# A change to a kernel

A Trainium2 kernel in raw Bass. Each change is traced through the code before it is run; then its result is given, and at the end why.

## The inputs

From the reference program:

~~~python
D_MODEL = 1024
BATCH = 1
SEQ = 512
DEPTH = 1
HEAD_DIM = 64
A_HEADS = D_MODEL // (2 * HEAD_DIM)
A_KV_HEADS = max(1, A_HEADS // 4)
A_WINDOW = 128
B_HEADS = D_MODEL // (2 * HEAD_DIM)
B_PATTERNS = ((128, 1), (512, 4), (2048, 16))
BLOCK = 128
ROPE_THETA = 10000.0
EPS = 1e-6
NEG = -1e30
A_WIDTH = A_HEADS * HEAD_DIM
A_KV_WIDTH = A_KV_HEADS * HEAD_DIM
B_WIDTH = B_HEADS * HEAD_DIM
MIX_WIDTH = A_WIDTH + B_WIDTH
IN_SPLITS = (A_WIDTH, A_KV_WIDTH, A_KV_WIDTH, A_WIDTH, B_WIDTH, B_WIDTH, B_WIDTH, B_WIDTH)
IN_WIDTH = sum(IN_SPLITS)
DEPTH_2 = 2
GRID_W = 64
CTX_LEN = 256
D_CONV = 512
CONV_K = 31
D_SSD = 512
SSD_HEADDIM = 64
SSD_HEADS = D_SSD // SSD_HEADDIM
SSD_GROUPS = 2
SSD_STATE = 128
SSD_CONV_K = 5
SSD_CHUNK = 128
D_BC = SSD_GROUPS * SSD_STATE
D_XBC = D_SSD + 2 * D_BC
D_MIX = D_CONV + D_SSD
D_IN = 2 * D_CONV + D_SSD + D_XBC + 2 * SSD_HEADS
MOE_GROUPS = 4
MOE_PER_GROUP = 4
N_EXPERTS = MOE_GROUPS * MOE_PER_GROUP
MOE_TOPK = 2
EXPERT_FF = 256
def setup_inputs(seed=0):
    out = dict(first_inputs(seed))
    for name, value in second_inputs(seed + 1).items():
        if name != "x":
            out[name + "_2"] = value
    return out
def setup_inputs(seed=0):
    import zlib
    import numpy as np
    out = dict(_drawn_inputs(seed))
    spreads = {}
    factors = {'q_norm_a': 5.551,
     'k_norm_a': 6.275,
     'sinks_a': 8.0,
     'q_norm_b': 5.507,
     'k_norm_b': 5.838,
     'ctx_2': 3.477,
     'c_ctx_2': 3.358,
     'g_mix_2': 5.319,
     'g_ffn_2': 4.681,
     'conv_b_2': 5.504,
     'conv_ln_g_2': 8.0,
     'conv_ln_b_2': 8.0,
     'ssd_conv_b_2': 5.42,
     'd_skip_2': 200.0,
     'ssd_norm_g_2': 7.756,
     'b_router_group_2': 8.0,
     'b_router_expert_2': 8.0,
     'g_final_2': 22.812}
    for name, (base, spread) in spreads.items():
        noise = np.random.default_rng([zlib.crc32(name.encode()), seed]).standard_normal(out[name].shape)
        drawn = base * np.exp(spread * noise) if base else spread * noise
        out[name] = jnp.asarray(drawn.astype(out[name].dtype))
    for name, factor in factors.items():
        out[name] = (out[name] * factor).astype(out[name].dtype)
    return out
~~~

## The kernel

This version passes the check below. Parts that the changes do not touch are left out, as marked.

~~~python
import concourse.bass as bass
from concourse import mybir
from contextlib import ExitStack
F32 = mybir.dt.float32
ALU = mybir.AluOpType
ACT = mybir.ActivationFunctionType
AX = mybir.AxisListType
P = 128
D = 1024
KC = D // P
SEQ, CTX = 512, 256
NXT, NCT = SEQ // P, CTX // P
NT = NXT + NCT
TOK = SEQ + CTX
EPS, LN_EPS = 1e-6, 1e-5
HD = 64
# ... lines 17 to 23 left out
CK, SK = 31, 5
DC = DS = 512
SH = 8
# ... lines 27 to 31 left out
C_ID, C_LE, C_LT, C_GE, C_GT, C_ONE = (P * n for n in range(6))
# ... lines 33 to 39 left out
V_L = 24
V_LN = 40
B_QK, B_SK, B_DTB, B_AL, B_DS, B_BR, B_GF = 0, 256, 264, 296, 328, 344, 384
NB = B_GF + D
NEVER = -1 << 30
class Mark:
    def __init__(self, sem, count, loop):
        self.sem, self.count, self.loop = sem, count, loop
    def value(self):
        if self.loop is None:
            return self.count
        return self.loop.value(self.sem, self.count)
class Loop:
# ... lines 53 to 70 left out
    def ahead(self, lane, less):
        return Mark(lane.sem, -less, self)
# ... lines 73 to 76 left out
        self.loop, self.sem, self.count = loop, sem, count
# ... lines 78 to 83 left out
class Lane:
    def __init__(self, book, eng, sem, by=1):
        self.book, self.eng, self.sem, self.by, self.count = book, eng, sem, by, 0
# ... lines 87 to 89 left out
    def mark(self, inst):
        inst.then_inc(self.sem, self.by)
        loop = self.book.loop
        if loop is None:
            self.count += self.by
            return Mark(self.sem, self.count, None)
        k = self.sem.name
        loop.local[k] = loop.local.get(k, 0) + self.by
        return Mark(self.sem, loop.local[k], loop)
    def last(self):
        loop = self.book.loop
        if loop is None:
            return Mark(self.sem, self.count, None)
        return Mark(self.sem, loop.local.get(self.sem.name, 0), loop)
    def need(self, *marks):
        best = {}
        todo = list(marks)
        while todo:
            m = todo.pop(0)
            if m is None:
                continue
            if isinstance(m, (list, tuple)):
                todo = list(m) + todo
                continue
            k = (m.sem.name, id(m.loop) if m.loop is not None and m.loop.i is not None else None)
            size = m.count if k[1] else m.value()
            if k not in best or best[k][0] < size:
                best[k] = (size, m)
        for (name, in_loop), (size, m) in best.items():
            if in_loop:
                if self.seen.get((name, in_loop), NEVER) >= size:
                    continue
                self.seen[name, in_loop] = size
            else:
                if self.seen.get(name, 0) >= size or size <= 0:
                    continue
                if self.book.loop is None:
                    self.seen[name] = size
            self.eng.wait_ge(m.sem, m.value())
def stage(nc, name):
    pass
def program(nc, ins, out, known):
    book = Book(known)
    ctx = ExitStack()
    with ctx:
        def sem(name):
            return ctx.enter_context(nc.semaphore(name))
        pe = Lane(book, nc.tensor, sem("pe_done"))
        dve = Lane(book, nc.vector, sem("dve_done"))
        act = Lane(book, nc.scalar, sem("act_done"))
        pool = Lane(book, nc.gpsimd, sem("pool_done"))
        sp = nc.sync
        PE, DVE, ACTE, POOL = nc.tensor, nc.vector, nc.scalar, nc.gpsimd
        lanes = [pe, dve, act, pool]
        spl = Lane(book, nc.sync, sem("sync_done"))
# ... lines 145 to 162 left out
        def phase(name=""):
            stage(nc, name)
            marks = [x.last() for x in lanes]
            for x in lanes:
                x.need(*marks)
        sb = ctx.enter_context(nc.sbuf_tensor("arena", [P, 53200], F32))
        top = [0]
        def place(n):
            at = top[0]
            top[0] += n
            return at
        def view(at, *dims):
            n = 1
            for d in dims:
                n *= d
            v = sb[:, at:at + n]
            if len(dims) == 2:
                v = v.rearrange("p (a b) -> p a b", b=dims[1])
            elif len(dims) == 3:
                v = v.rearrange("p (a b c) -> p a b c", b=dims[1], c=dims[2])
            return v
        NSLOT = 4
        SLOT = KC * 512
        ring_at = place(NSLOT * SLOT)
        resid = view(place(NT * D), NT, D)
        const = view(place(NCONST), NCONST)
        vec = view(place(5 * P), 5 * P)
        bc = view(place(NB), NB)
        mods = view(place(LAYERS * 48 * 2), LAYERS, 48, 2)
        router = view(place(LAYERS * KC * 20), LAYERS, KC, 20)
        gate_at = place(2 * D)
        gates = view(gate_at, 2, D)
        stat_at = place(1024)
        zone = top[0]
        ident = const[:, C_ID:C_ID + P]
        ones = const[:, C_ONE:C_ONE + P]
        psum = [ctx.enter_context(nc.psum_tensor(f"psum{n}", [P, 512], F32)) for n in range(8)]
        bank_free = [None] * 8
        turn = [0]
        def bank():
            n = turn[0] % 8
            turn[0] += 1
            pe.need(bank_free[n])
            return n
        slot_full = [Lane(book, None, sem(f"slot_full{n}"), 16) for n in range(NSLOT)]
        slot_free = [None] * NSLOT
        slot_turn = [0]
        def slot_view(n, width):
            return sb[:, ring_at + n * SLOT:ring_at + n * SLOT + KC * width].rearrange("p (k n) -> p k n", n=width)
        def fetch(src, width):
            n = slot_turn[0] % NSLOT
            slot_turn[0] += 1
            spl.need(slot_free[n])
            dst = slot_view(n, width)
            return dst, slot_full[n].mark(sp.dma_start(dst, src.rearrange("(k p) n -> p k n", p=P))), n
        tok_dram = [nc.dram_tensor(f"tokens{l}", (SEQ if l == LAYERS - 1 else TOK, D), F32, kind="Internal").ap() for l in range(LAYERS)]
        out_dram = [nc.dram_tensor(f"expert_out{l}", (NE * BLOCKS[l] * P, D), F32, kind="Internal").ap() for l in range(LAYERS)]
        tok_stored = Lane(book, None, sem("tokens_stored"), 16)
# ... lines 221 to 226 left out
        def load(dst, src):
            nc.scalar.dma_start(dst, src).then_inc(s_small, 16)
# ... lines 229 to 236 left out
        for l in range(LAYERS):
            at = V_L + l * V_LN
# ... lines 239 to 245 left out
        def load_bc(at, src):
            n = src.shape[-1]
            load(bc[:, at:at + n], src.partition_broadcast(P))
        for n, name in enumerate(("q_norm_a", "k_norm_a", "q_norm_b", "k_norm_b")):
            load_bc(B_QK + n * HD, ins[name][0])
        load_bc(B_SK, ins["sinks_a"][0])
        for l in range(LAYERS):
            load_bc(B_DTB + l * 16, ins["dt_bias_2"][l].rearrange("a h -> (a h)"))
            load_bc(B_AL + l * 16, ins["a_log_2"][l].rearrange("a h -> (a h)"))
            load_bc(B_DS + l * 8, ins["d_skip_2"][l])
            load_bc(B_BR + l * 20, ins["b_router_group_2"][l])
# ... lines 257 to 263 stand in the diff
            x.need(m_small)
        nrow = [V_L + 2 * V_LN, 96, 4 * CK, 4 * CK, 80]
        b = bank()
        for g in range(4):
            m = pe.mark(PE.transpose(psum[b][:, g * P:g * P + nrow[g]], rows[0:nrow[g], g, :], ident[0:nrow[g], 0:nrow[g]]))
        b2 = bank()
        m2 = pe.mark(PE.transpose(psum[b2][:, 0:nrow[4]], rows[0:nrow[4], 4, :], ident[0:nrow[4], 0:nrow[4]]))
        dve.need(m)
        for g in range(4):
            mv = dve.mark(DVE.tensor_copy(vec[:, g * P:g * P + nrow[g]], psum[b][:, g * P:g * P + nrow[g]]))
        dve.need(m2)
        mv = dve.mark(DVE.tensor_copy(vec[:, 4 * P:4 * P + nrow[4]], psum[b2][:, 0:nrow[4]]))
        bank_free[b] = bank_free[b2] = mv
        cvec = view(stat_at, KC, 2)
        act.need(mv)
# ... lines 279 to 303 stand in the diff
                act.need(act.last())
                act.mark(ACTE.activation(scratch, src(t), ACT.Square, accum_out=stats[:, at + t:at + t + 1]))
            a, z = at + tiles[0], at + tiles[-1] + 1
            dve.need(act.last())
            m = dve.mark(DVE.tensor_scalar(stats[:, a:z], stats[:, a:z], 1.0 / width, eps, ALU.mult, ALU.add))
# ... lines 309 to 343 left out
        def tok_product(xT, t, w, width, cols=0, start=True, stop=True, kc=KC, b=None, off=0):
            if b is None:
                b = bank()
            for k in range(kc):
                i = PE.matmul(psum[b][:, off:off + width], xT[:, k, t * P:(t + 1) * P], w[:, k, cols:cols + width],
                              start=k == 0, stop=k == kc - 1)
            return b, pe.mark(i)
        z = zone
        hT = view(z, KC, SEQ); z += KC * SEQ
# ... lines 353 to 388 left out
        def rotary(b, m, kind, heads, t, dst, dup):
            n = heads * HD
            slot = unit[0] % 3
# ... lines 392 to 419 left out
            m3 = dve.mark(DVE.tensor_tensor(r3, q3, cosg[:, kind, t:t + 1, :].to_broadcast([P, heads, HD]), ALU.mult))
            dve.need(m2, m3)
            if dup:
                m3 = dve.mark(DVE.tensor_tensor(r3, r3, c3, ALU.add))
# ... lines 424 to 428 left out
            else:
                m3 = dve.mark(DVE.tensor_tensor(r3, r3, c3, ALU.add))
            reads["crs"] = m3
            turns.append((rot, slot, m3, heads, t, dst, dup))
        def turn_heads():
            rot, slot, m3, heads, t, dst, dup = turns.pop(0)
# ... lines 435 to 450 left out
        def in_piece(c0, width, use):
            w, ready, s = fetch(ins["w_in"][0][:, c0:c0 + width], width)
# ... lines 453 to 491 left out
        on = view(tmp_at, 4, HD)
# ... lines 493 to 597 left out
        def transposed(src, tiles, k_of, dst, dst_k, scale=None):
# ... lines 599 to 616 left out
        transposed(mix, list(range(NXT)), KC, mT, 0)
        phase()
        for h in range(2):
            w, ready, s = fetch(ins["w_out"][0][:, h * 512:(h + 1) * 512], 512)
            pe.need(ready)
            for t in range(NXT):
                b, m = tok_product(mT, t, w, 512)
                dve.need(m)
                r = resid[:, t, h * 512:(h + 1) * 512]
# ... lines 626 to 632 stand in the diff
            streams = [(xt, 0), (ct, 1)]
            full = [(xt, 0)] if last else streams
            vl = V_L + l * V_LN
            V_GM, V_GF, V_CB, V_LG, V_LB, V_SB, V_SN = vl, vl + 8, vl + 16, vl + 20, vl + 24, vl + 28, vl + 36
            effs = view(stat_at + 256, 2, KC, 2)
# ... lines 638 to 643 left out
            def gate_rows(g0):
                for _, which in full:
                    for h in range(2):
                        b = bank()
                        for k in range(4):
                            col = mods[:, l, g0 + 4 * h + k, which:which + 1].to_broadcast([P, P])
                            i = PE.matmul(psum[b][:, k * P:(k + 1) * P], col, ident, start=True, stop=True)
                        m = pe.mark(i)
                        act.need(m)
                        bank_free[b] = act.mark(ACTE.activation(gates[:, which, h * 512:(h + 1) * 512], psum[b][:], ACT.Copy))
            z = zone
            hT = view(z, KC, TOK); h_at = z; z += KC * TOK
            sg_at = z; sg = view(z, 4, TOK); z += 4 * TOK
# ... lines 657 to 668 stand in the diff
            xbcx = view(xp_at, KC, SEQ + SK - 1)
            xbcc = view(xp_at + KC * (SEQ + SK - 1), KC, CTX + SK - 1)
            mz = pool.mark(POOL.memset(view(vc_at, 3672), 0.0))
            mz = pool.mark(POOL.memset(view(xp_at, KC * (TOK + 2 * (SK - 1))), 0.0))
            H2 = CK // 2
            H5 = SK // 2
            def feature_piece(c0, which_streams, use, nf=4):
                w, ready, s = fetch(ins["w_in_2"][l][:, c0:c0 + 128 * nf], 128 * nf)
                pe.need(ready)
                for f in range(nf):
                    for ts, which in which_streams:
                        b = bank()
                        n = len(ts) * P
                        for k in range(KC):
                            i = PE.matmul(psum[b][:, 0:n], w[:, k, f * P:(f + 1) * P], hT[:, k, ts[0] * P:ts[0] * P + n],
                                          start=k == 0, stop=k == KC - 1)
                        m = pe.mark(i)
                        use(b, m, f, ts, which, n)
                slot_free[s] = m
            def use_sig(b, m, f, ts, which, n):
                act.need(m)
                bank_free[b] = act.mark(ACTE.activation(sg[:, f, ts[0] * P:ts[0] * P + n], psum[b][:, 0:n], ACT.Sigmoid))
            def use_u(b, m, f, ts, which, n):
                dve.need(m, mz, act.last())
                s3 = sg[:, f, ts[0] * P:ts[0] * P + n]
                p3 = psum[b][:, 0:n]
                if which == 1:
                    o = v3[:, f, H2:H2 + CTX]
                elif f < 2:
                    o = v1[:, f, :, H2:H2 + GRID_W]
                    s3 = s3.rearrange("p (r c) -> p r c", c=GRID_W)
                    p3 = p3.rearrange("p (r c) -> p r c", c=GRID_W)
# ... lines 701 to 714 stand in the diff
                for t in ts:
                    b, m = tok_product(hT, t, w, 512)
                    act.need(m)
                    bank_free[b] = act.mark(ACTE.activation(zs[:, t, :], psum[b][:], ACT.Silu))
            slot_free[s] = m
            feature_piece(1536, streams, use_xbc(0))
            if last:
                feature_piece(2048, streams, use_xbc(4), nf=2)
                feature_piece(2304, full, use_xbc(6), nf=2)
            else:
                feature_piece(2048, streams, use_xbc(4))
            w, ready, s = fetch(ins["w_in_2"][l][:, 2560:2576], 16)
            pe.need(ready)
            dt = view(stat_at + 320, NT, 16)
            dta = view(stat_at + 416, NT, 16)
            e1 = view(stat_at + 512, NT, 16)
            av = view(stat_at + 608, 16)
            b = bank()
            for t in range(NT):
                for k in range(KC):
# ... lines 735 to 740 stand in the diff
                                           bc[:, B_DTB + 16 * l:B_DTB + 16 * l + 16].unsqueeze(1).to_broadcast([P, NT, 16]), ALU.add))
            bank_free[b] = m
            act.need(m)
            m = act.mark(ACTE.activation(e1, dt, ACT.Abs))
            act.need(m)
            m = act.mark(ACTE.activation(e1, e1, ACT.Exp, scale=-1.0))
            act.need(m)
            m = act.mark(ACTE.activation(e1, e1, ACT.Ln, bias=1.0))
            ma = act.mark(ACTE.activation(av, bc[:, B_AL + 16 * l:B_AL + 16 * l + 16], ACT.Exp))
            dve.need(m)
# ... lines 751 to 773 stand in the diff
                for j in range(1, CK):
                    dve.need(m)
                    m = dve.mark(DVE.scalar_tensor_tensor(o, v1[:, c, :, j:j + GRID_W], wide(j, c), o, ALU.mult, ALU.add))
            for c in range(2):
                o = cy[:, 2 + c, 0:SEQ]
                m = dve.mark(DVE.tensor_scalar(o, v2[:, c, :], wide(H2, 2 + c), vec[:, V_CB + 2 + c:V_CB + 3 + c], ALU.mult, ALU.add))
                for d in range(1 - ROWS, ROWS):
                    if d == 0:
                        continue
# ... lines 783 to 786 left out
            if not last:
                for c in range(4):
                    o = cy[:, c, SEQ:TOK]
                    m = dve.mark(DVE.tensor_scalar(o, v3[:, c, 0:CTX], wide(0, c), vec[:, V_CB + c:V_CB + c + 1], ALU.mult, ALU.add))
# ... lines 791 to 797 stand in the diff
            for ts, which in full:
                a, n = ts[0] * P, len(ts) * P
                b = bank()
                for c in range(4):
                    i = PE.matmul(psum[b][:, 0:n], ones, cy[:, c, a:a + n], start=c == 0, stop=c == 3)
                m = pe.mark(i)
                act.need(m, dve.last())
                m = act.mark(ACTE.activation(mu[:, 0:n], psum[b][:, 0:n], ACT.Copy, scale=1.0 / DC))
                bank_free[b] = m
# ... lines 807 to 818 left out
                bank_free[b] = m
# ... lines 820 to 823 left out
                dve.need(m)
                m = dve.mark(DVE.tensor_tensor(cy[:, :, a:a + n], cy[:, :, a:a + n],
                                               rs[:, 0:n].unsqueeze(1).to_broadcast([P, 4, n]), ALU.mult))
                act.need(m)
# ... lines 828 to 865 stand in the diff
                              dta[:, :, 8 * d:8 * d + 8], start=True, stop=True)
            i = PE.matmul(psum[b][:, 192:288].rearrange("p (t h) -> p t h", h=16), ones, dta, start=True, stop=True)
            m = pe.mark(i)
            act.need(m)
            act.mark(ACTE.activation(ex, psum[b][:, 0:192].rearrange("p (k t h) -> p k t h", t=NT, h=8), ACT.Exp))
            m = act.mark(ACTE.activation(tot, psum[b][:, 192:288].rearrange("p (t h) -> p t h", h=16), ACT.Exp))
            bank_free[b] = m
# ... lines 873 to 965 stand in the diff
            dve.need(m)
            m = dve.mark(DVE.tensor_tensor(ys[:, 0:len(mt), :], ys[:, 0:len(mt), :],
                                           stats[:, 0:len(mt)].unsqueeze(2).to_broadcast([P, len(mt), DS]), ALU.mult))
            phase()
            syT = view(xp_at, 4, TOK)
            for ts, _ in full:
                transposed(ys, ts, 4, syT, 0, lambda k: vec[:, V_SN + k:V_SN + k + 1])
            phase()
            prod = view(h_at, 4, 512)
            uses = [None] * 4
            for h in range(2):
                w, ready, s = fetch(ins["w_out_2"][l][:, h * 512:(h + 1) * 512], 512)
                pe.need(ready)
                for ts, which in full:
                    for t in ts:
                        b = bank()
                        for k in range(KC):
                            src = cy[:, k, t * P:(t + 1) * P] if k < 4 else syT[:, k - 4, t * P:(t + 1) * P]
# ... lines 984 to 994 left out
            NB_ = BLOCKS[l]
# ... lines 996 to 1030 left out
            for t in mt:
                which = 0 if t < NXT else 1
# ... lines 1033 to 1071 left out
            def first_max(src, n):
                mx, oh, free = tile(n_t, 1), tile(n_t, n), tile(n_t, 1)
# ... lines 1074 to 1090 left out
            for g in range(NG):
                dst = el if g == 0 else pr
# ... lines 1093 to 1189 left out
            def pair_of_experts(lp, i, more):
                def old(key):
# ... lines 1192 to 1212 left out
                def turn(n):
                    u, k = blocks[n]
                    g, s = u * NB_ + k, n % 2
                    bs = bk(gathered[g], n=2)
# ... lines 1217 to 1264 left out
                def store(n):
                    s = n % 2
                    act.need(*use[f"y{s}"])
                    dst = out_dram[l].rearrange("(b p) d -> b p d", p=P)[slc(2 * NB_ * i + n), :, :].rearrange("b p d -> (b p) d")
# ... lines 1269 to 1312 left out
            for n, t in enumerate(mt):
                which = 0 if t < NXT else 1
# ... lines 1315 to 1335 left out
            kept = [(x, x.sem, x.count, x.seen) for x in (pe, dve, act, pool, spl)]
            spl.need(*slot_free)
            with nc.If(busiest > CAP):
                for x, nm in zip((pe, dve, act, pool, spl), ("pe", "dve", "act", "pool", "sync")):
                    x.sem, x.count, x.seen = sem(f"overflow{l}_{nm}_done"), 0, {}
                    book.sems[x.sem.name] = x.sem
                o_full = [Lane(book, None, sem(f"overflow{l}_{nm}_full"), 16) for nm in ("gu", "down")]
# ... lines 1343 to 1393 left out
                for t in mt:
                    which = 0 if t < NXT else 1
                    m = dve.mark(DVE.tensor_tensor(acc[:, t, :], acc[:, t, :], gates[:, which, :], ALU.mult))
                    dve.need(m)
                    m = dve.mark(DVE.tensor_tensor(resid[:, t, :], resid[:, t, :], acc[:, t, :], ALU.add))
                phase("overflow end")
                spl.need(pe.last())
            for n in range(8):
                bank_free[n] = None
# ... lines 1403 to 1412 stand in the diff
            sp.dma_start(out[0, t * P:(t + 1) * P, :], yo[:, t, :]).then_inc(s_out, 16)
        sp.wait_ge(s_out, 16 * NXT)
    return book.found
_NAMES = ["x", "norm_gain", "w_in", "q_norm_a", "k_norm_a", "sinks_a", "q_norm_b", "k_norm_b", "w_out", "c_2", "ctx_2",
          "c_ctx_2", "w_ada_2", "b_ada_2", "g_mix_2", "g_ffn_2", "w_in_2", "conv_w_2", "conv_b_2", "conv_ln_g_2",
          "conv_ln_b_2", "ssd_conv_w_2", "ssd_conv_b_2", "dt_bias_2", "a_log_2", "d_skip_2", "ssd_norm_g_2",
          "w_out_2", "w_router_group_2", "b_router_group_2", "w_router_expert_2", "b_router_expert_2", "w_gate_2",
          "w_up_2", "w_down_2", "g_final_2"]
# ... lines 1421 to 1444 left out
def kernel(**inputs):
# ... lines 1446 to 1451 left out
    for _ in range(2):
        nc = bacc.Bacc("TRN2", target_bir_lowering=False, num_devices=1)
        ins = {n: nc.dram_tensor("in_" + n, a.shape, mybir.dt.from_np(a.dtype), kind="ExternalInput").ap()
# ... lines 1455 to 1459 left out
~~~

## The check

Each version is built for the chip and then run in the instruction-level simulator with its race detector on. The run must end, and the outputs must be finite and agree with the reference within bounds. A version can fail by a data race, a semaphore race, a deadlock, NaN or inf, wrong values, a read of memory that it has not written, or a refusal by the build. The simulator fills memory that was never written with NaN and refuses most reads of bytes that still belong to an earlier tile.

## Change 1, to the kernel above

~~~diff
--- before.py
+++ after.py
@@ -257,7 +257,6 @@
             load_bc(B_BR + l * 20 + 4, ins["b_router_expert_2"][l])
             load(router[:, l, :, 0:4], ins["w_router_group_2"][l].rearrange("(k p) n -> p k n", p=P))
             load(router[:, l, :, 4:20], ins["w_router_expert_2"][l].rearrange("(k p) n -> p k n", p=P))
-        load_bc(B_GF, ins["g_final_2"])
         load(resid[:, NXT:NT, :], ins["ctx_2"][0].rearrange("(t p) d -> p t d", p=P))
         m_small = Mark(s_small, small[0], None)
         for x in lanes:
@@ -279,25 +278,42 @@
         for j, at in enumerate((V_C, V_CC)):
             m_cvec = act.mark(ACTE.activation(cvec[:, :, j], vec[:, at:at + KC], ACT.Silu))
         phase()
-        def ada_piece(l, n):
-            w, ready, s = fetch(ins["w_ada_2"][l][:, n * 512:(n + 1) * 512], 512)
-            pe.need(ready)
+        arow = [bc[:, B_GF + n * 512:B_GF + (n + 1) * 512] for n in range(2)]
+        arow_free = [None] * 2
+        ada_late = []
+        def ada_turn():
+            l, n, s, m = ada_late.pop(0)
             b = bank()
+            pe.need(m)
             for f in range(4):
-                for k in range(KC):
-                    i = PE.matmul(psum[b][:, 2 * f:2 * f + 2], w[:, k, f * P:(f + 1) * P], cvec[:, k, :],
-                                  start=k == 0, stop=k == KC - 1)
-            m = pe.mark(i)
-            slot_free[s] = m
-            dve.need(m)
+                i = PE.transpose(psum[b][:, 2 * f:2 * f + 2], arow[s][0:2, f * P:(f + 1) * P], ident[0:2, 0:2])
+            arow_free[s] = pe.mark(i)
+            dve.need(arow_free[s])
             bias = vec[:, P + l * 48 + 4 * n:P + l * 48 + 4 * n + 4].unsqueeze(2).to_broadcast([P, 4, 2])
             bank_free[b] = dve.mark(DVE.tensor_tensor(
                 mods[:, l, 4 * n:4 * n + 4, :], psum[b][:, 0:8].rearrange("p (f j) -> p f j", j=2), bias, ALU.add))
+        def ada_piece(l, n):
+            w, ready, slot = fetch(ins["w_ada_2"][l][:, n * 512:(n + 1) * 512], 512)
+            pe.need(ready)
+            b = bank()
+            for k in range(KC):
+                i = PE.matmul(psum[b][0:2, :], cvec[:, k, :], w[:, k, :], start=k == 0, stop=k == KC - 1)
+            m = pe.mark(i)
+            slot_free[slot] = m
+            s = n % 2
+            act.need(m, arow_free[s])
+            m = act.mark(ACTE.activation(arow[s][0:2, :], psum[b][0:2, :], ACT.Copy))
+            bank_free[b] = m
+            if ada_late:
+                ada_turn()
+            ada_late.append((l, n, s, m))
         ada_todo = [(l, n) for l in range(LAYERS) for n in range(12)]
         def some_ada(n):
             for _ in range(n):
                 if ada_todo:
                     ada_piece(*ada_todo.pop(0))
+                    if not ada_todo or ada_todo[0][1] == 0:
+                        ada_turn()
         stats = view(stat_at + 16, 96)
         def rms_rows(tiles, width, src, scratch, at=0, eps=EPS):
             for t in tiles:
@@ -626,7 +642,6 @@
                 bank_free[b] = dve.mark(DVE.tensor_tensor(r, r, psum[b][:], ALU.add))
             slot_free[s] = m
         phase()
-        some_ada(12)
         for l in range(LAYERS):
             last = l == LAYERS - 1
             xt, ct = list(range(NXT)), list(range(NXT, NT))
@@ -657,12 +672,12 @@
             vc_at = z; z += 3672
             zs_at = z; zs = view(z, NT, DS); z += NT * DS
             xp_at = z; z += KC * (TOK + 2 * (SK - 1))
+            t5_at = z; z += TOK
             assert z <= 53200, z
             xn = view(sg_at, NT, D)
             normed_features(streams, hT, xn,
                             lambda k, w: effs[:, 0, k, w:w + 1], lambda k, w: mods[:, l, k, w:w + 1])
-            phase()
-            gate_rows(16)
+            phase("inproj")
             v1 = view(vc_at, 2, ROWS, GRID_W + CK - 1)
             v2 = view(vc_at + 2 * ROWS * (GRID_W + CK - 1), 2, SEQ)
             v3 = view(vc_at + 2 * ROWS * (GRID_W + CK - 1) + 2 * SEQ, 4, CTX + CK - 1)
@@ -701,14 +716,17 @@
                 else:
                     o = v2[:, f - 2, :]
                 bank_free[b] = dve.mark(DVE.tensor_tensor(o, p3, s3, ALU.mult))
+                u_done.append(bank_free[b])
             def use_xbc(c):
                 def f_(b, m, f, ts, which, n):
                     act.need(m, mz)
                     dst = (xbcx, xbcc)[which][:, c + f, H5:H5 + n]
-                    bank_free[b] = act.mark(ACTE.activation(dst, psum[b][:, 0:n], ACT.Copy))
+                    bank_free[b] = xbc_in[c + f, which] = act.mark(ACTE.activation(dst, psum[b][:, 0:n], ACT.Copy))
                 return f_
+            xbc_in, u_done = {}, []
             feature_piece(512, full, use_sig)
             feature_piece(0, full, use_u)
+            m_u = u_done[-1]
             w, ready, s = fetch(ins["w_in_2"][l][:, 1024:1536], 512)
             pe.need(ready)
             for ts, which in full:
@@ -735,6 +753,7 @@
                     i = PE.matmul(psum[b][:, 16 * t:16 * t + 16], hT[:, k, t * P:(t + 1) * P], w[:, k, :],
                                   start=k == 0, stop=k == KC - 1)
             m = pe.mark(i)
+            m_in = m
             slot_free[s] = m
             dve.need(m)
             m = dve.mark(DVE.tensor_tensor(dt, psum[b][:, 0:16 * NT].rearrange("p (t n) -> p t n", n=16),
@@ -751,23 +770,10 @@
             m = dve.mark(DVE.scalar_tensor_tensor(dt, dt, 0.0, e1, ALU.max, ALU.add))
             dve.need(m, ma)
             m = dve.mark(DVE.scalar_tensor_tensor(dta, dt, -1.0, av.unsqueeze(1).to_broadcast([P, NT, 16]), ALU.mult, ALU.mult))
-            phase()
-            xbc = view(h_at, KC, TOK)
-            def taps5(src, c, n, o):
-                cw = lambda j: vec[:, 4 * P + 40 * l + 8 * j + c:4 * P + 40 * l + 8 * j + c + 1]
-                m = dve.mark(DVE.tensor_scalar(o, src[:, c, 0:n], cw(0), vec[:, V_SB + c:V_SB + c + 1], ALU.mult, ALU.add))
-                for j in range(1, SK):
-                    dve.need(m)
-                    m = dve.mark(DVE.scalar_tensor_tensor(o, src[:, c, j:j + n], cw(j), o, ALU.mult, ALU.add))
-                act.need(m)
-                return act.mark(ACTE.activation(o, o, ACT.Silu))
-            for c in range(KC):
-                taps5(xbcx, c, SEQ, xbc[:, c, 0:SEQ])
-                if c < 6 or not last:
-                    taps5(xbcc, c, CTX, xbc[:, c, SEQ:TOK])
             cy = view(sg_at, 4, TOK)
             def wide(j, c):
                 return vec[:, (2 + l) * P + 4 * j + c:(2 + l) * P + 4 * j + c + 1]
+            dve.need(m_u, act.last())
             for c in range(2):
                 o = cy[:, c, 0:SEQ].rearrange("p (r w) -> p r w", w=GRID_W)
                 m = dve.mark(DVE.tensor_scalar(o, v1[:, c, :, 0:GRID_W], wide(0, c), vec[:, V_CB + c:V_CB + c + 1], ALU.mult, ALU.add))
@@ -791,7 +797,40 @@
                     for j in range(1, CK):
                         dve.need(m)
                         m = dve.mark(DVE.scalar_tensor_tensor(o, v3[:, c, j:j + CTX], wide(j, c), o, ALU.mult, ALU.add))
-            phase()
+            m_cy = m
+            t5 = (view(t5_at, SEQ), view(t5_at + SEQ, CTX))
+            t5_free = [None, None]
+            m_xbc = {}
+            for c in [0, 1, 2, 3, 4, 5, 6, 7]:
+                for which in range(2):
+                    if which and last and c >= 6:
+                        continue
+                    src, n = (xbcx, xbcc)[which], (SEQ, CTX)[which]
+                    cw = lambda j: vec[:, 4 * P + 40 * l + 8 * j + c:4 * P + 40 * l + 8 * j + c + 1]
+                    o = t5[which]
+                    dve.need(xbc_in[c, which], t5_free[which])
+                    m = dve.mark(DVE.tensor_scalar(o, src[:, c, 0:n], cw(0), vec[:, V_SB + c:V_SB + c + 1], ALU.mult, ALU.add))
+                    for j in range(1, SK):
+                        dve.need(m)
+                        m = dve.mark(DVE.scalar_tensor_tensor(o, src[:, c, j:j + n], cw(j), o, ALU.mult, ALU.add))
+                    act.need(m)
+                    t5_free[which] = m_xbc[c, which] = act.mark(ACTE.activation(src[:, c, 0:n], o, ACT.Silu))
+            def xb(c, t):
+                src, a = (xbcx, t * P) if t < NXT else (xbcc, (t - NXT) * P)
+                return src[:, c, a:a + P]
+            tk = view(h_at, NT, 6 * P)
+            pe.need(pe.last())
+            act.need(pe.last())
+            for c0, n in ((0, 4), (4, 2)):
+                for t in range(NT):
+                    b = bank()
+                    for j in range(n):
+                        pe.need(m_xbc[c0 + j, 0 if t < NXT else 1])
+                        i = PE.transpose(psum[b][:, j * P:(j + 1) * P], xb(c0 + j, t), ident)
+                    m = pe.mark(i)
+                    act.need(m, m_in)
+                    bank_free[b] = m_tk = act.mark(ACTE.activation(tk[:, t, c0 * P:(c0 + n) * P], psum[b][:, 0:n * P], ACT.Copy))
+            phase("layernorm")
             sqv = view(vc_at, 4, 512)
             mu = view(vc_at + 2048, 512)
             rs = view(vc_at + 2560, 512)
@@ -828,38 +867,33 @@
                 for c in range(4):
                     m = act.mark(ACTE.activation(cy[:, c, a:a + n], cy[:, c, a:a + n], ACT.Silu,
                                                  scale=vec[:, V_LG + c:V_LG + c + 1], bias=vec[:, V_LB + c:V_LB + c + 1]))
-            tk = view(xp_at, NT, 6 * P)
-            for t in range(NT):
-                for c0, n in ((0, 4), (4, 2)):
-                    b = bank()
-                    for j in range(n):
-                        i = PE.transpose(psum[b][:, j * P:(j + 1) * P], xbc[:, c0 + j, t * P:(t + 1) * P], ident)
-                    m = pe.mark(i)
-                    x = (dve, act)[t % 2]
-                    x.need(m)
-                    o, q = tk[:, t, c0 * P:(c0 + n) * P], psum[b][:, 0:n * P]
-                    bank_free[b] = x.mark(DVE.tensor_copy(o, q) if t % 2 == 0 else ACTE.activation(o, q, ACT.Copy))
-            phase()
-            za = h_at
+            phase("ssd")
+            def borrow():
+                n = slot_turn[0] % NSLOT
+                slot_turn[0] += 1
+                for x in (pool, act, dve):
+                    x.need(slot_free[n])
+                return n
+            sets = [borrow(), borrow()]
+            def part(j, at, *dims):
+                return view(ring_at + sets[j] * SLOT + at, *dims)
+            rowf = [part(j, 0, SH, P) for j in range(2)]
+            rowb = [part(j, SH * P, SH, P) for j in range(2)]
+            em = [part(j, 2 * SH * P, SH, P) for j in range(2)]
+            xd = [part(j, 3 * SH * P, 2, DS) for j in range(2)]
+            za = h_at + NT * 6 * P
             ex = view(za, 4, NT, SH); za += 4 * NT * SH
             tot = view(za, NT, 16); za += NT * 16
-            grow = view(za, SH, P); za += SH * P
-            xw = view(za, DS); za += DS
-            hst = view(za, DS); za += DS
-            yt = view(za, DS); za += DS
-            assert za <= h_at + 4 * TOK
-            za = xp_at + NT * 6 * P
-            md = view(za, SH, P); za += SH * P
-            assert za <= 53200
-            ef = view(vc_at + 3072 - 3072, 8)
-            za = xp_at + NT * 6 * P + SH * P
-            ys_at = vc_at
-            ys = view(ys_at, NT, DS)
-            E_at = za
-            ef = view(za, SH, P); za += SH * P
-            assert za <= 53200 + 0, za
-            eb = grow
-            dt_dir = lambda t, d: dt[:, t, 8 * d:8 * d + 8]
+            sm = view(za, 2, 2, P); za += 4 * P
+            yt0 = view(za, DS); za += DS
+            assert za <= h_at + KC * TOK
+            yts = [yt0, view(t5_at, DS)]
+            hs_ = [[view(xp_at + (2 * d + j) * DS, DS) for j in range(2)] for d in range(2)]
+            assert 4 * DS <= 4 * (SEQ + SK - 1)
+            xws = [view(xp_at + KC * (SEQ + SK - 1) + d * DS, DS) for d in range(2)]
+            ys = view(vc_at, NT, DS)
+            mt = [q for ts, _ in full for q in ts]
+            h3 = lambda x: x.rearrange("p (h n) -> p h n", n=HD)
             b = bank()
             for n, (msk, d) in enumerate(((C_LE, 0), (C_GE, 1), (C_GT, 0), (C_LT, 1))):
                 i = PE.matmul(psum[b][:, 48 * n:48 * n + 48].rearrange("p (t h) -> p t h", h=8), const[:, msk:msk + P],
@@ -873,93 +907,118 @@
             dve.need(m)
             for d in range(2):
                 m_ex = dve.mark(DVE.tensor_tensor(ex[:, 2 + d, :, :], ex[:, 2 + d, :, :], dt[:, :, 8 * d:8 * d + 8], ALU.mult))
+            m_h = [dve.mark(DVE.memset(hs_[d][0], 0.0)) for d in range(2)]
+            y_at = {}
             def cst(c):
                 return const[:, c:c + P]
             def per_head(x, n):
                 return x.unsqueeze(2).to_broadcast([P, SH, n])
-            for ts, which in full:
-                for t in ts:
-                    cols = slice(t * P, (t + 1) * P)
-                    bs = bank()
-                    for g in range(2):
-                        i = PE.matmul(psum[bs][:, g * P:(g + 1) * P], xbc[:, 4 + g, cols], xbc[:, 6 + g, cols], start=True, stop=True)
-                    m_s = pe.mark(i)
-                    for d in range(2):
-                        row, colm, keep = ((C_GT, C_LE, C_LE), (C_LT, C_GE, C_GE))[d]
-                        pool.need(pe.last(), dve.last())
-                        mg = pool.mark(POOL.tensor_tensor(grow, cst(row).unsqueeze(1).to_broadcast([P, SH, P]),
-                                                          per_head(dta[:, t, 8 * d:8 * d + 8], P), ALU.mult))
-                        mm = pool.mark(POOL.tensor_tensor(md, cst(keep).unsqueeze(1).to_broadcast([P, SH, P]),
-                                                          per_head(dt_dir(t, d), P), ALU.mult))
-                        pe.need(mg)
-                        e = (ef, eb)[d]
-                        for q in range(2):
-                            b = bank()
-                            for h in range(4):
-                                i = PE.matmul(psum[b][:, h * P:(h + 1) * P], grow[:, 4 * q + h, :], cst(colm), start=True, stop=True)
-                            m = pe.mark(i)
-                            act.need(m, dve.last())
-                            if d and q == 0:
-                                hold = (b, m)
-                                continue
-                            if d:
-                                bb, _ = hold
-                                bank_free[bb] = act.mark(ACTE.activation(e[:, 0:4, :], psum[bb][:].rearrange("p (h l) -> p h l", l=P), ACT.Exp))
-                            bank_free[b] = act.mark(ACTE.activation(e[:, 4 * q:4 * q + 4, :], psum[b][:].rearrange("p (h l) -> p h l", l=P), ACT.Exp))
-                        dve.need(act.last(), mm)
-                        m = dve.mark(DVE.tensor_tensor(e, e, md, ALU.mult))
-                    dve.need(m)
-                    m = dve.mark(DVE.tensor_tensor(ef, ef, eb, ALU.add))
-                    dve.need(m, m_s)
-                    for g in range(2):
-                        m = dve.mark(DVE.tensor_tensor(ef[:, 4 * g:4 * g + 4, :], ef[:, 4 * g:4 * g + 4, :],
-                                                       psum[bs][:, g * P:(g + 1) * P].unsqueeze(1).to_broadcast([P, 4, P]), ALU.mult))
-                    bank_free[bs] = m
-                    pool.mark(POOL.tensor_tensor(ys[:, t, :].rearrange("p (h n) -> p h n", n=HD), tk[:, t, 0:DS].rearrange("p (h n) -> p h n", n=HD),
-                                                 per_head(bc[:, B_DS + 8 * l:B_DS + 8 * l + 8], HD), ALU.mult))
+            set_free, seg = [None, None], {}
+            def within_1(n):
+                t, j = mt[n], n % 2
+                pool.need(set_free[j])
+                for o, msk, d in ((rowf[j], C_GT, 0), (rowb[j], C_LT, 1)):
+                    mg = pool.mark(POOL.tensor_tensor(o, cst(msk).unsqueeze(1).to_broadcast([P, SH, P]),
+                                                      per_head(dta[:, t, 8 * d:8 * d + 8], P), ALU.mult))
+                for d in range(2):
+                    mx = pool.mark(POOL.tensor_tensor(h3(xd[j][:, d, :]), h3(tk[:, t, 0:DS]), per_head(dt[:, t, 8 * d:8 * d + 8], HD), ALU.mult))
+                y_at[t] = pool.mark(POOL.tensor_tensor(h3(ys[:, t, :]), h3(tk[:, t, 0:DS]), per_head(bc[:, B_DS + 8 * l:B_DS + 8 * l + 8], HD), ALU.mult))
+                bs = bank()
+                for g in range(2):
+                    i = PE.matmul(psum[bs][:, g * P:(g + 1) * P], xb(4 + g, t), xb(6 + g, t), start=True, stop=True)
+                m_s = pe.mark(i)
+                pe.need(mg)
+                es = []
+                for q in range(2):
                     b = bank()
-                    pe.need(m)
-                    for h in range(SH):
-                        i = PE.matmul(psum[b][:, h * HD:(h + 1) * HD], ef[:, h, :], tk[:, t, h * HD:(h + 1) * HD], start=True, stop=True)
+                    for h in range(4):
+                        o = psum[b][:, h * P:(h + 1) * P]
+                        PE.matmul(o, rowf[j][:, 4 * q + h, :], cst(C_LE), start=True, stop=False)
+                        i = PE.matmul(o, rowb[j][:, 4 * q + h, :], cst(C_GE), start=False, stop=True)
                     m = pe.mark(i)
-                    dve.need(m, pool.last())
-                    bank_free[b] = dve.mark(DVE.tensor_tensor(ys[:, t, :], ys[:, t, :], psum[b][:], ALU.add))
-            for d in range(2):
-                dve.need(pe.last())
-                m_h = dve.mark(DVE.memset(hst, 0.0))
-                order = (ct + xt) if d == 0 else (ct[::-1] + xt[::-1])
-                for t in order:
-                    cols = slice(t * P, (t + 1) * P)
-                    if t in [q for ts, _ in full for q in ts]:
+                    act.need(m, set_free[j])
+                    bank_free[b] = act.mark(ACTE.activation(em[j][:, 4 * q:4 * q + 4, :], psum[b][:].rearrange("p (h l) -> p h l", l=P), ACT.Exp))
+                seg[n] = (bs, m_s, act.last(), mx)
+            def within_2(n):
+                t, j = mt[n], n % 2
+                bs, m_s, m_e, mx = seg[n]
+                dve.need(m_s)
+                for d, keep in ((0, C_LE), (1, C_GE)):
+                    m = dve.mark(DVE.tensor_tensor(sm[:, d, :, :], psum[bs][:, 0:2 * P].rearrange("p (g l) -> p g l", l=P),
+                                                   cst(keep).unsqueeze(1).to_broadcast([P, 2, P]), ALU.mult))
+                bank_free[bs] = m
+                dve.need(m, m_e)
+                for d, o in ((0, rowf[j]), (1, rowb[j])):
+                    m = dve.mark(DVE.tensor_tensor(o.rearrange("p (g h) l -> p g h l", g=2), em[j].rearrange("p (g h) l -> p g h l", g=2),
+                                                   sm[:, d, :, :].unsqueeze(2).to_broadcast([P, 2, 4, P]), ALU.mult))
+                b = bank()
+                pe.need(m, mx)
+                for h in range(SH):
+                    o = psum[b][:, h * HD:(h + 1) * HD]
+                    PE.matmul(o, rowf[j][:, h, :], xd[j][:, 0, h * HD:(h + 1) * HD], start=True, stop=False)
+                    i = PE.matmul(o, rowb[j][:, h, :], xd[j][:, 1, h * HD:(h + 1) * HD], start=False, stop=True)
+                m = pe.mark(i)
+                set_free[j] = m
+                dve.need(m, y_at[t])
+                bank_free[b] = y_at[t] = dve.mark(DVE.tensor_tensor(ys[:, t, :], ys[:, t, :], psum[b][:], ALU.add))
+            order = [ct + xt, ct[::-1] + xt[::-1]]
+            xw_free, yt_free = [None, None], [None, None]
+            h_read = [[None, None], [None, None]]
+            def across(n):
+                for d in range(2):
+                    t = order[d][n]
+                    old, new = hs_[d][n % 2], hs_[d][1 - n % 2]
+                    b2 = None
+                    if n < NT - 1:
+                        pool.need(m_ex, xw_free[d])
+                        mw = pool.mark(POOL.tensor_tensor(h3(xws[d]), h3(tk[:, t, 0:DS]), per_head(ex[:, 2 + d, t, :], HD), ALU.mult))
+                        b2 = bank()
+                        pe.need(mw)
+                        for g in range(2):
+                            i = PE.matmul(psum[b2][:, g * 256:(g + 1) * 256], tk[:, t, DS + g * P:DS + (g + 1) * P], xws[d][:, g * 256:(g + 1) * 256], start=True, stop=True)
+                        m_st = xw_free[d] = pe.mark(i)
+                    if t in mt:
                         b = bank()
-                        pe.need(m_h)
+                        pe.need(m_h[d])
                         for g in range(2):
-                            i = PE.matmul(psum[b][:, g * 256:(g + 1) * 256], xbc[:, 6 + g, cols], hst[:, g * 256:(g + 1) * 256], start=True, stop=True)
+                            i = PE.matmul(psum[b][:, g * 256:(g + 1) * 256], xb(6 + g, t), old[:, g * 256:(g + 1) * 256], start=True, stop=True)
                         m = pe.mark(i)
-                        dve.need(m, m_ex)
-                        m = dve.mark(DVE.tensor_tensor(yt.rearrange("p (h n) -> p h n", n=HD), psum[b][:].rearrange("p (h n) -> p h n", n=HD),
-                                                       per_head(ex[:, d, t, :], HD), ALU.mult))
+                        h_read[d][n % 2] = m
+                        dve.need(m, m_ex, yt_free[d])
+                        m = dve.mark(DVE.tensor_tensor(h3(yts[d]), h3(psum[b][:]), per_head(ex[:, d, t, :], HD), ALU.mult))
                         bank_free[b] = m
-                        dve.need(m)
-                        m = dve.mark(DVE.tensor_tensor(ys[:, t, :], ys[:, t, :], yt, ALU.add))
-                    if t == order[-1]:
+                        later.append((d, t, m))
+                    if n < NT - 1:
+                        dve.need(m_h[d], h_read[d][1 - n % 2])
+                        m = dve.mark(DVE.tensor_tensor(h3(new), h3(old), per_head(tot[:, t, 8 * d:8 * d + 8], HD), ALU.mult))
+                        dve.need(m, m_st)
+                        m_h[d] = bank_free[b2] = dve.mark(DVE.tensor_tensor(new, new, psum[b2][:], ALU.add))
+                        later.append((d, -1, None))
+                for d, t, m in later:
+                    if t < 0:
                         continue
-                    pool.need(m_ex, pe.last())
-                    mw = pool.mark(POOL.tensor_tensor(xw.rearrange("p (h n) -> p h n", n=HD), tk[:, t, 0:DS].rearrange("p (h n) -> p h n", n=HD),
-                                                      per_head(ex[:, 2 + d, t, :], HD), ALU.mult))
-                    b = bank()
-                    pe.need(mw)
-                    for g in range(2):
-                        i = PE.matmul(psum[b][:, g * 256:(g + 1) * 256], tk[:, t, DS + g * P:DS + (g + 1) * P], xw[:, g * 256:(g + 1) * 256], start=True, stop=True)
-                    m = pe.mark(i)
-                    dve.need(m, m_h)
-                    m = dve.mark(DVE.tensor_tensor(hst.rearrange("p (h n) -> p h n", n=HD), hst.rearrange("p (h n) -> p h n", n=HD),
-                                                   per_head(tot[:, t, 8 * d:8 * d + 8], HD), ALU.mult))
-                    dve.need(m)
-                    m_h = dve.mark(DVE.tensor_tensor(hst, hst, psum[b][:], ALU.add))
-                    bank_free[b] = m_h
-            dve.need(dve.last())
-            mt = [q for ts, _ in full for q in ts]
+                    pool.need(m, y_at[t])
+                    y_at[t] = yt_free[d] = pool.mark(POOL.tensor_tensor(ys[:, t, :], ys[:, t, :], yts[d], ALU.add))
+                later.clear()
+            later = []
+            steps = max(len(mt) + 1, NT)
+            for n in range(len(mt) + 1):
+                if n < len(mt):
+                    within_1(n)
+                if n >= 1:
+                    within_2(n - 1)
+                if not last and n < len(mt):
+                    some_ada(1)
+            for n in range(NT):
+                across(n)
+                if not last:
+                    some_ada(1)
+            for n in range(2):
+                slot_free[sets[n]] = pe.last()
+            act.need(act.last())
+            gate_rows(16)
+            phase("ssd out")
+            yt = yt0
             m = dve.mark(DVE.tensor_tensor(ys[:, 0:len(mt), :], ys[:, 0:len(mt), :], zs[:, 0:len(mt), :], ALU.mult))
             act.need(m)
             m = rms_rows(mt, DS, lambda t: ys[:, t, :], yt)
@@ -1403,10 +1462,14 @@
             for x, s_, c_, n_ in kept:
                 x.sem, x.count, x.seen = s_, c_, n_
             assert all(x.last().value() == x.count for x in lanes)
+        s_gf = sem("final_gain_loaded")
+        spl.need(pe.last(), act.last())
+        sp.dma_start(bc[:, B_GF:B_GF + D], ins["g_final_2"].partition_broadcast(P)).then_inc(s_gf, 16)
         yo = view(zone, NXT, D)
         m = rms_rows(list(range(NXT)), D, lambda t: resid[:, t, :], yo[:, 0, :])
         dve.need(m)
         s_out = sem("out_stored")
+        dve.need(Mark(s_gf, 16, None))
         for t in range(NXT):
             m = dve.mark(DVE.scalar_tensor_tensor(yo[:, t, :], resid[:, t, :], stats[:, t:t + 1], bc[:, B_GF:B_GF + D], ALU.mult, ALU.mult))
             spl.need(m)
~~~

### Trace

**Step 1, the hunks in order.**
- 257: the early load of `B_GF` goes.
- 279: `ada_piece` now makes a 2 x 512 row, ACT copies it to `arow` (in `bc` at `B_GF`), and `ada_turn` transposes it one piece later. Each piece takes one ring slot and up to two PSUM banks.
- 626: `some_ada(12)` before the layer loop goes.
- 657: `t5_at` adds 768 words; the phase and early `gate_rows(16)` go.
- 701, 735: marks `xbc_in`, `m_u`, `m_in`.
- 751, 791: taps write `t5`, Silu writes back into the padded source, `tk` moves to `h_at`.
- 828, 873: the SSD part is rewritten with two borrowed ring slots, two-stage `within_1`/`within_2`, `across`, and interleaved `some_ada(1)`.
- 1403: `g_final_2` is loaded late under a new semaphore.

**Step 2, `ada_piece`.** The matmul has `cvec[:, k, :]` [128,2] stationary and `w[:, k, :]` [128,512] moving, giving `psum[b][0:2, :]`, exactly one bank. The transpose takes `arow[s][0:2, 128 columns]` with `ident[0:2, 0:2]` to [128,2]. Operands are in SBUF and outputs in PSUM. `act.need(m, arow_free[s])` guards the row and `pe.need(m)` guards the read. `cvec` occupies `stat_at` words 0..15 and `stats` starts at 16. Legal and ordered.

**Step 3, count of pieces.** `ada_todo` has 24 entries. In layer 0 (`last` false) `mt` has 6 tiles, so the within loop calls `some_ada(1)` 6 times and `across` 6 times: 12, enough for layer 1. The first 12 must come from left-out lines, as they did for the old `some_ada(12)`. The test `ada_todo[0][1] == 0` flushes the last piece of a layer, so `ada_late` is empty on entry to the SSD of layer 0.

**Step 4, space.** Known parts up to `zone` are 16384+6144+640+1408+192+320+2048+1024 = 28160 words plus `NCONST`. The layer needs 6144+3072+3672+3072+6208+768 = 22936. The sum is 51096 + `NCONST` against 53200. `NCONST` is left out, so the total cannot be formed. Inside `h_at`: 4608+192+96+512+512 = 5920, below 6144. `hs_` takes 2048 of 2064 words and `xws` takes 1024 of 1040.

**Step 5, taps and `tk`.** DVE needs `xbc_in[c, which]` and `t5_free[which]`; ACT needs the last tap, then overwrites the source that those taps read. Each transpose needs `m_xbc`. The copy into `tk`, over `hT`, needs `m_in`, which follows the last `hT` matmul in PE order. `hs_` overwrites channels 0..3 only after `phase("layernorm")` and `phase("ssd")`. These hold.

**Step 6, the borrowed slots.** `borrow()` takes `slot_turn % 4` and advances it. Let the two slots be s and s+1. They hold `rowf`, `rowb`, `em`, `xd`: 1024*3+1024 = 4096 words, the whole `SLOT`. Does a later `fetch` avoid them? `fetch` is printed and unchanged: `n = slot_turn[0] % NSLOT`, then `spl.need(slot_free[n])`.
- Trip n=0: `within_1(0)` fills set 0; `some_ada(1)` fetches into s+2.
- Trip n=1: `within_1(1)` fills set 1, `within_2(0)` runs; the fetch goes to s+3.
- Trip n=2: `within_1(2)` refills set 0, `within_2(1)` runs; the fetch takes slot s. Its width is 512, so the DMA covers all 4096 words.

`slot_free[s]` is still the mark from before the borrow, because the borrowing code sets it again only by `slot_free[sets[n]] = pe.last()` after both loops. The sync engine is not in `lanes`, so `phase` does not hold it either. Its two preceding fetches wait only on the old marks of s+2 and s+3. The DMA into slot s is therefore ordered with no `rowf`, `em` or `xd` access of trips 0 to 2, nor with the reads by `within_2(2)` in trip 3. In reverse, `within_1(4)` waits on `set_free[0]`, a mark of the SSD matmuls, and not on `slot_full` or the ada piece's `slot_free`. So Pool can also overwrite `w` under the ada matmuls. Nothing orders either pair.

**Step 7, PSUM turns in the same loop.** Start at bank c.
- Trip 0: `within_1(0)` takes c, c+1, c+2; `ada_piece` takes c+3; `ada_late` is empty, so no turn.
- Trip 1: `within_1(1)` takes c+4 (`bs`), c+5, c+6; `within_2(0)` takes c+7; ada takes c+8, and the turn c+9.
- Trip 2: `within_1(2)` takes c+10, c+11, c+12. Modulo 8, c+12 is c+4.

Bank c+4 still holds the scores of tile 1. They are read only by `within_2(1)`, issued afterwards, which sets `bank_free[bs] = m` there. `bank()` for c+12 thus waits on an older mark. PE writes the exponent products of tile 2 into that bank while DVE, waiting on `m_s` of tile 1, may be reading it. The PE write waits on Pool's `mg` and on `set_free[0]` from `within_2(0)`, neither of which follows the DVE read. This is a second unordered pair, a PE write against a DVE read in one bank and the same quadrants; the Trainium skill's PSUM page treats such overlap as a collision error. If the write wins, the scores are wrong too. In the middle, trip 3 repeats it: trip 2 starts at c+10, and its `bs` meets the last bank of `within_1(3)`, c+18. The last layer has no `some_ada`, so there the turns are 4 a trip and this clash is absent.

**Step 8, the rest.** `across` keeps `b2` for one further bank only, and `h_read` and `m_h` guard the two state buffers. `xws` is guarded by `xw_free`, `yts` by `yt_free`. `later` exists before the first call. The late `g_final_2` load waits on PE and ACT, the users of `arow`, and DVE waits on the full 16. These close.

**Step 9, weighing.** Two faults stand, both in layer 0's SSD loop and both needing no rare schedule: the weight DMA into borrowed slots, and the PSUM bank that comes round after eight turns. Each is an access pair with no ordering edge, which a race detector should report before outputs are compared. Wrong values would follow only if it missed both. A refusal for space remains possible through the unseen `NCONST`, with low weight. The forecast is a data race.

Verdict before the run: it fails with a data race (chance of passing: 3 in 100).

### Result

The version failed with a data race.

~~~text
RaceCondition: Single-core race (core 0)
WRITE(arena) without proper synchronization with prior op WRITE(arena) that updates slot_full3 to 112, but this WRITE only waited on slot_full3 >= 96. The prior op is SDMA packets on HWDGE queue of SP (qSPDynamicHW) engines 0,1,2,3,4,5,6,7,8,9,10,11,12,13,14,15 (#29 on engine 0).
Prior Instruction I-3747 :  SP DMACopy out=[dt.float32@arena_set+12288:[[53200, 128], [512, 8], [1, 512]]] in=[dt.float32@in_w_ada_2_set+6292480:[[6144, 128], [786432, 8], [1, 512]]] queue=qSPDynamicHW mode=Copy oob_is_err=True cce_op=AluOpType.bypass single_packet=False ant_dge_precooked=True  update:S[slot_full3]+=16
Current Instruction I-3573 :  PL TensorTensor wait:S[act_done]>=355 out=[dt.float32@arena_set+12288:[[53200, 128], [1, 1024]]] in=[dt.float32@arena_set+23040:[[53200, 128], [0, 8], [1, 128]], dt.float32@arena_set+29612:[[53200, 128], [1, 8], [0, 128]]] op=AluOpType.mult  update:S[pool_done]++1
~~~

## Trying a fix

Step 6. `arena` word 12288 is slot 3, here `sets[0]`. The DMA bringing `slot_full3` to 112 is layer 1's piece n=2, trip 2's fetch; the colliding Pool write waits only on `act_done` 355. `fetch` must skip borrowed slots. Step 7's live `bs` needs the same protection.

~~~diff
--- before.py
+++ after.py
@@ -200,5 +200,9 @@
         bank_free = [None] * 8
         turn = [0]
+        lent_banks = set()
+        lent_slots = set()
         def bank():
+            while turn[0] % 8 in lent_banks:
+                turn[0] += 1
             n = turn[0] % 8
             turn[0] += 1
@@ -211,4 +215,6 @@
             return sb[:, ring_at + n * SLOT:ring_at + n * SLOT + KC * width].rearrange("p (k n) -> p k n", n=width)
         def fetch(src, width):
+            while slot_turn[0] % NSLOT in lent_slots:
+                slot_turn[0] += 1
             n = slot_turn[0] % NSLOT
             slot_turn[0] += 1
@@ -872,4 +878,5 @@
                 n = slot_turn[0] % NSLOT
                 slot_turn[0] += 1
+                lent_slots.add(n)
                 for x in (pool, act, dve):
                     x.need(slot_free[n])
@@ -928,4 +935,5 @@
                     i = PE.matmul(psum[bs][:, g * P:(g + 1) * P], xb(4 + g, t), xb(6 + g, t), start=True, stop=True)
                 m_s = pe.mark(i)
+                lent_banks.add(bs)
                 pe.need(mg)
                 es = []
@@ -948,4 +956,5 @@
                                                    cst(keep).unsqueeze(1).to_broadcast([P, 2, P]), ALU.mult))
                 bank_free[bs] = m
+                lent_banks.discard(bs)
                 dve.need(m, m_e)
                 for d, o in ((0, rowf[j]), (1, rowb[j])):
@@ -1016,4 +1025,5 @@
             for n in range(2):
                 slot_free[sets[n]] = pe.last()
+                lent_slots.clear()
             act.need(act.last())
             gate_rows(16)
~~~

Ada pieces alternate between the two unborrowed slots, each waiting on its last PE reader; `pe.last()` orders the next fetch into a lent slot. At most two `bs` banks are lent, leaving six, and each is released with its DVE mark. No space is added. The remaining risk is left-out code that relies on the old slot or bank turn, or another race that the first one hid. A pass is likelier than not. Chance of passing: 82 in 100.

The patched version passed the check.

The run confirms that skipping the lent slots removes the reported race; it was not run on a chip. The patch cures the fault and keeps the change, but leaves the interleaved ada pieces two slots to fetch ahead in, not four. The bank hunk was not tested alone, so the runs do not prove its need; that rests on the count in Step 7.

## Why change 1 failed

The deciding rule is in the code: a slot's turn gives no ordering; `fetch` is held back only by `slot_free`, and the borrowing left the old mark there. Before the change no fetch stood inside the SSD loops and the buffers of those loops lay outside the ring, so the loops gave a slot no second user. A chip would be harmed too (not run): the Trainium skill's DMA page gives only semaphore waits as ordering, so weights and `rowf` can overwrite each other.

The trace in hindsight. Step 6 decided it: the third fetch returning to the first borrowed slot is the reported pair. Two claims there are false. The first is that nothing orders `within_1(4)` after the ada matmuls. Its `set_free[0]` was set by `within_2(2)` in trip 3, after the ada matmuls of trip 2 on PE, whose matmuls complete in program order; that wait covers them. Pool can still overwrite `w` under those matmuls, but through tile 2: its `xd` writes come after `mg`, the only Pool mark of tile 2 that PE waits on before them. The second is that the DMA is not ordered with the reads by `within_2(2)` in trip 3. PE waited on `ready` for the ada matmuls of trip 2, and DVE waited on the transposes issued behind them in `ada_turn`, so those reads follow the DMA. What stays unordered is the DMA against the accesses to that slot in trips 0 to 2, whichever comes first.

Step 7 recounts correctly: c+12 meets c+4, and c+18 meets c+10. The message does not show it, but the patched version removes it with `lent_banks`. Step 1 misreads the hunk at 657: a phase stays there as `phase("inproj")`, and only `gate_rows(16)` moves away; the forecast does not rest on this. Step 3's first twelve pieces rested on left-out lines. Step 4's doubt closes: the build refused nothing.

To carry over. When a change borrows slots of a rotating ring and still fetches through that ring, run the turn counter through the borrowed span and check which mark the DMA queue waits on. Do the same for PSUM banks read one stage later.
